# Batched product of attention weights and values over 96 heads

A Trainium2 kernel in Tile, and a series of changes to it. Each change is traced through the code, then its result is given.

The kernel works through 96 heads in 24 groups of four, two units per group, so the tensor engine runs 48 units. Pool DMAs load and cast each unit's weights to bf16 into one of two `abf` buffers; the tensor engine transposes them into PSUM, the vector and scalar engines copy them to `at`, and the products with the spread values in `vbf` are transposed back and copied into the five slots of `osb`. Pool stores the slots of groups 0 to 17 and the sync engine those of groups 18 to 23. Most ordering is by hand-written semaphores: `s_abf` and `s_second` announce loads, `s_t`, `s_cp`, `s_last`, `s_ot`, `s_m` and `s_back` order the engines within a unit, `s_out`, `s_free` and `s_go` tie units to stores, and `s_half` ties the last two units to their second pieces. The sync engine turns finished transfers into grants on `s_free`, `s_go`, `s_vr` and `s_half`.

## The reference

~~~python
import numpy as np
def setup_inputs():
    batch, n_heads, seq, head_dim = 8, 12, 1024, 64
    return {
        "attn_weights": np.random.randn(batch, n_heads, seq, seq).astype(np.float32),
        "v": np.random.randn(batch, n_heads, seq, head_dim).astype(np.float32),
    }
def reference(attn_weights: np.ndarray, v: np.ndarray) -> np.ndarray:
    return np.einsum('bhqs,bhsd->bhqd', attn_weights, v).astype(np.float32)
import numpy as _np_drawn
_drawn = setup_inputs
def setup_inputs():
    _np_drawn.random.seed(5946337)
    return _drawn()
~~~

## The kernel

This version passes the check below.

~~~python
from contextlib import ExitStack
import concourse.bass as bass
import concourse.tile as tile
from concourse import bass_utils, mybir
from concourse.bass import ds, ts
from concourse._compat import with_exitstack
@with_exitstack
def kernel_body(
    ctx: ExitStack,
    tc: tile.TileContext,
    attn_weights: bass.AP,
    v: bass.AP,
    out: bass.AP,
):
    nc = tc.nc
    fp32 = mybir.dt.float32
    bf16 = mybir.dt.bfloat16
    PE, DVE, ACT = (getattr(mybir.EngineType, x) for x in ("PE", "DVE", "Activation"))
    B, H, Q, S = attn_weights.shape
    D = v.shape[-1]
    NH = B * H
    P = 128
    VH = 4
    VP = P // VH
    G = Q // VP // 2
    GH = G // 2
    HP = P // 2
    KW = S // (2 * P)
    SB = S // P
    V8 = 2 * VH
    VB = S // (P // V8) // SB
    VR = 32
    NV = NH // VH
    NU = 2 * NV
    HELD_FROM = NV - 10
    BY_SYNC = NV - 6
    NO = 8 + 2
    V_SLOT = 4
    V_AT_ONCE = 4
    V_LOADS = {2: 2, **{q: V_AT_ONCE for q in range(V_AT_ONCE, NV, V_AT_ONCE)}}
    HALVED = NU - 2
    BURSTS = {8: ((0, 8),), 16: ((8, 2), (10, 4))}
    ENDS = [2 * q + 2 for q in BURSTS] + [NU]
    WHOLE = [n - m for m, n in zip([0] + ENDS, ENDS)]
    def slot(q):
        return q % NO // 2
    attn_q = attn_weights.rearrange("b (hq four) (p r) s -> (b hq) (four p) (r s)", four=VH, p=VP)
    out_h = out.rearrange("b h q d -> (b h) q d")
    def out_n(q, fours):
        return out_h[ds(q * VH, fours * VH)].rearrange(
            "(n eight) (p r) d -> (eight p) n (r d)", eight=V8, p=P // V8
        )
    v_h = v.rearrange("b h q d -> (b h) q d")
    def v_n(q, fours):
        return v_h[ds(q * VH, fours * VH)].rearrange(
            "(n eight) (p r) d -> (eight p) n (r d)", eight=V8, p=P // V8
        )
    def on_dve(g):
        return g % 8 in (0, 2, 4, 5, 7)
    def count_of(g):
        return sum(on_dve(x) == on_dve(g) for x in range(g + 1))
    PER_DVE = sum(on_dve(g) for g in range(G))
    PER_ACT = G - PER_DVE
    s_end = nc.alloc_semaphore("s_end")
    sem = tc.alloc_semaphore
    sb = lambda name, shape, dt: nc.alloc_sbuf_tensor(name, shape, dt).ap()
    ident = sb("ident", [P, P], fp32)
    spread = sb("spread", [P, V8, P + VB - 1], bf16)
    abf = [sb(f"abf{i}", [P, G, S], bf16) for i in range(2)]
    at = sb("at", [P, G, KW, P, 2], bf16)
    vr = sb("vr", [P, V_AT_ONCE // 2, VB, SB * D], bf16)
    vbf = sb("vbf", [P, SB, VH, D], bf16)
    ot = sb("ot", [P, GH, P], fp32)
    osb = sb("osb", [P, NO // 2, 4 * G, D], fp32)
    v32 = osb[:, V_SLOT // 2, ds(0, 2 * G)].rearrange("p r d -> p (r d)")
    v_first = v_n(0, 2)[:, 0].rearrange("p (half x) -> p half x", half=2)
    vr_first = vr[:, 0].rearrange("p (half b) x -> p half (b x)", half=2)
    bank = [nc.alloc_psum_tensor(f"bank{i}", [P, 512], fp32).ap() for i in range(8)]
    pt = [b.rearrange("p (k j) -> p k j", k=KW) for b in bank[:4]]
    po = bank[4:6]
    px = bank[6:8]
    s_abf = [sem(f"s_abf{i}") for i in range(2)]
    s_second = {n: sem(f"s_second{n}") for n in range(HALVED, NU)}
    s_v0, s_v, s_cast = sem("s_v0"), sem("s_v"), sem("s_cast")
    s_osb = sem("s_osb")
    s_held = sem("s_held")
    s_t = {True: sem("s_t_dve"), False: sem("s_t_act")}
    s_sp, s_m = sem("s_sp"), sem("s_m")
    s_back = sem("s_back")
    s_cp = [sem(f"s_cp{g}") for g in range(G - 4)]
    s_last, s_ot, s_vbf = sem("s_last"), sem("s_ot"), sem("s_vbf")
    s_out, s_fin = sem("s_out"), sem("s_fin")
    s_const, s_vr = sem("s_const"), sem("s_vr")
    s_go, s_half, s_free = sem("s_go"), sem("s_half"), sem("s_free")
    nc.sync.dma_start(out=v32, in_=v_first[:, 0])
    with tc.tile_critical(sync_engine=mybir.EngineType.Pool, no_gpsimd_drain=True):
        pe = nc.tensor
        def transpose_g(a, g, n):
            if g >= 4:
                pe.wait_ge(s_cp[g - 4], n)
            words = a[:, g].bitcast(fp32).rearrange("p (c k) -> p k c", k=KW)
            for k in range(KW):
                last = pe.matmul(
                    out=pt[g % 4][:, k],
                    lhsT=words[:, k],
                    rhs=ident,
                    is_transpose=True,
                    start=(k == 0),
                    stop=(k == KW - 1),
                )
            last.then_inc(s_t[on_dve(g)])
        def spread_v(n, banks):
            for pair in ((0, 2), (1, 3)):
                for b in range(VB):
                    for h in pair:
                        j = n % 2 * VH + h
                        rows = ds(j * (P // V8) // VR * VR, VR)
                        last = pe.matmul(
                            out=banks[h],
                            lhsT=spread[rows, j, ds(VB - 1 - b, P)],
                            rhs=vr[rows, n // 2, b],
                            start=(b == 0),
                            stop=(b == VB - 1),
                        )
                        if b == VB - 1:
                            last.then_inc(s_sp)
        def transpose_back():
            for j0 in range(0, GH, 4):
                for j in range(4):
                    last = pe.matmul(
                        out=px[j0 // 4][:, ds(j * P, P)],
                        lhsT=ot[:, j0 + j],
                        rhs=ident,
                        is_transpose=True,
                        start=(j == 0),
                        stop=(j == 3),
                    )
                last.then_inc(s_back)
        def multiply(outs, h, half):
            n = 0
            for kw in range(KW):
                for par in range(2):
                    last = pe.matmul(
                        out=outs,
                        lhsT=vbf[:, 2 * kw + par, h],
                        rhs=at[:, ds(half * GH, GH), kw, ds(h * VP, VP), par],
                        start=(n == 0),
                        stop=(n == SB - 1),
                    )
                    n += 1
            return last
        def pe_unit(i, n, both, loaded, it):
            pe.wait_ge(*loaded)
            pe.wait_ge(s_go, n)
            for g in range(G):
                if g == GH:
                    pe.wait_ge(s_half, n)
                transpose_g(abf[i], g, n)
            pe.wait_ge(s_ot, both)
            if i == 0:
                pe.wait_ge(s_vr, it)
                which = pe.snap((it - 1) % V_AT_ONCE)
                with pe.If(which > 1):
                    with pe.If(which > 2):
                        spread_v(3, po + px)
                    with pe.Else():
                        spread_v(2, po + px)
                with pe.Else():
                    with pe.If(which > 0):
                        spread_v(1, po + px)
                    with pe.Else():
                        spread_v(0, po + px)
                pe.wait_ge(s_vbf, it * 4)
            transpose_back()
            pe.wait_ge(s_last, both)
            for hp in range(2):
                for h in range(2):
                    for half in range(2):
                        outs = po[hp][ds(half * D, D), ds(h * GH * VP, GH * VP)]
                        last = multiply(outs, 2 * hp + h, half)
                last.then_inc(s_m)
        pe.wait_ge(s_const, 4)
        with nc.Fori(1, NV + 1, 1, engines=(PE,)) as it:
            loaded = pe.snap(it * 16)
            second = pe.snap(it * 2)
            first = pe.snap(second - 1)
            both = pe.snap(it * 4)
            pe_unit(0, first, pe.snap(both - 2), (s_abf[0], loaded), it)
            pe_unit(1, second, both, (s_abf[1], loaded), it)
        pe.wait_ge(s_ot, 2 * (NU + 1))
        transpose_back()
        def engine(dve):
            eng = nc.vector if dve else nc.scalar
            copy = nc.vector.tensor_copy if dve else nc.scalar.copy
            per = PER_DVE if dve else PER_ACT
            e = 0 if dve else 1
            def spread_copy(h, ps, count):
                eng.wait_ge(s_sp, count)
                copy(
                    out=vbf[:, :, h], in_=ps.rearrange("p (k d) -> p k d", k=SB)
                ).then_inc(s_vbf)
            def back_copy(rows, n, k, count):
                eng.wait_ge(s_back, count)
                for pp in range(2):
                    last = copy(
                        out=rows[ds(n // 2 % 2 * HP, HP), ds(pp * 2 * G + n % 2 * G, G)].rearrange(
                            "p (half j) d -> p j half d", half=2
                        )[:, ds(4 * k, 4)],
                        in_=px[k][ds(pp * HP, HP)].rearrange(
                            "p (j half d) -> p j half d", half=2, d=D
                        ),
                    )
                return last
            def back_copies(rows, n, count, free=None):
                if free is not None:
                    eng.wait_ge(s_free, free)
                for k in range(2):
                    last = back_copy(rows, n, k, count + k + 1)
                last.then_inc(s_out)
            def copy_g(g, count):
                eng.wait_ge(s_t[dve], count)
                ins = copy(
                    out=at[:, g].rearrange("c k j two -> c (k j two)"),
                    in_=bank[g % 4].bitcast(bf16),
                )
                if g < G - 4:
                    ins.then_inc(s_cp[g])
                elif g == (G - 1 if dve else G - 2):
                    ins.then_inc(s_last)
            def product(count):
                eng.wait_ge(s_m, count)
                copy(
                    out=ot.rearrange("c j (pp h p) -> c h j pp p", pp=2, h=VH)[:, ds(2 * e, 2)],
                    in_=po[e].rearrange("c (h j p pp) -> c h j pp p", h=2, j=GH, pp=2),
                ).then_inc(s_ot)
            mine = [g for g in range(G) if on_dve(g) == dve]
            def unit(n, base, rows, free):
                of_t, of_sp, of_back, of_m = base
                for g in mine:
                    copy_g(g, of_t + (n * per + count_of(g)))
                if n % 2 == 0:
                    spread_copy(e, po[e], of_sp + (2 * n + 2 * e + 2))
                    spread_copy(2 + e, px[e], of_sp + (2 * n + 2 * e + 2))
                if not dve:
                    back_copies(rows, (n - 1) % un, of_back + 2 * n, free)
                product(of_m + (2 * n + e + 1))
            un = 4
            with nc.Fori(1, NU // un + 1, 1, engines=(DVE if dve else ACT,)) as it:
                base = [eng.snap(it * (un * k) - un * k) for k in (per, 2, 2, 2)]
                if dve:
                    for n in range(un):
                        unit(n, base, None, None)
                else:
                    now = eng.snap((it - 1) % (NO // 2))
                    before = eng.snap((it + (NO // 2 - 2)) % (NO // 2))
                    free = eng.snap(it + 0)
                    for n, q in enumerate((before, now, now, now)):
                        rows = osb[:, ds(q, 1)].rearrange("p one r d -> p (one r) d")
                        unit(n, base, rows, free if n == 1 else None)
            k = 1 - e
            back_copy(osb[:, slot(NV - 1)], NU - 1, k, 2 * NU + k + 1).then_inc(s_fin)
        nc.vector.memset(ident, 0.0).then_inc(s_const)
        nc.vector.memset(spread, 0.0).then_inc(s_const)
        for h in range(2):
            nc.vector.memset(ot[:, :, ds(h * HP, HP)], 0.0).then_inc(s_ot)
        for half in range(2):
            part = ds(half * (SB * D * VB // 4), SB * D * VB // 4)
            last = nc.vector.tensor_copy(out=vr_first[:, 0, part], in_=v32[:, part])
        last.then_inc(s_cast)
        engine(True)
        engine(False)
        nc.scalar.wait_ge(s_held, 16 * (BY_SYNC - HELD_FROM) // 2)
        pool = nc.gpsimd
        def load_attn(n):
            pieces = [(0, G)] if n < HALVED else [(0, GH), (GH, GH)]
            for g0, gn in pieces:
                pool.dma_start(
                    out=abf[n % 2][:, ds(g0, gn)].rearrange("p g s -> p (g s)"),
                    in_=attn_q[n // 2][:, ds((n % 2 * G + g0) * S, gn * S)],
                ).then_inc(s_abf[n % 2] if g0 == 0 else s_second[n], 16)
        def load_v(q, fours):
            pool.dma_start(
                out=vr[:, ds(q % V_AT_ONCE // 2, fours // 2)].rearrange("p n b x -> p n (b x)"),
                in_=v_n(q, fours),
            ).then_inc(s_v, 16)
        def store(q, fours, eng, done, ready=None):
            eng.wait_ge(s_out, ready or 2 * (q + fours) + 1)
            at_slot = osb[:, ds(slot(q), fours // 2)].rearrange("p n r d -> p n (r d)")
            eng.dma_start(
                out=out_n(q, fours), in_=at_slot,
                **({"single_packet": True} if eng is pool and fours == 2 else {}),
            ).then_inc(done, 16)
        def store_2(q):
            store(q, 2, pool, s_held)
        load_attn(0)
        pool.dma_start(out=vr_first[:, 1], in_=v_first[:, 1]).then_inc(s_v0, 16)
        load_attn(1)
        tc.wait_critical_data_deps()
        pool.wait_ge(s_const, 2)
        pool.affine_select(
            out=ident,
            in_=ident,
            compare_op=mybir.AluOpType.not_equal,
            fill=1.0,
            base=0,
            pattern=[[-1, P]],
            channel_multiplier=1,
        ).then_inc(s_const)
        pool.wait_ge(s_const, 3)
        pool.affine_select(
            out=spread,
            in_=spread,
            compare_op=mybir.AluOpType.not_equal,
            fill=1.0,
            base=VB - 1,
            pattern=[[-P, V8], [-1, P + VB - 1]],
            channel_multiplier=VB,
        ).then_inc(s_const)
        for n in range(NU - 2):
            q, i = n // 2, n % 2
            if i == 0 and q + 1 in V_LOADS:
                pool.wait_ge(s_sp, 4 * (q + 1))
                load_v(q + 1, V_LOADS[q + 1])
            pool.wait_ge(s_t[True], (n + 1) * PER_DVE)
            load_attn(n + 2)
            if i == 0 and q in BURSTS:
                for q0, fours in BURSTS[q]:
                    store(q0, fours, pool, s_osb)
        for q in range(HELD_FROM, BY_SYNC, 2):
            store_2(q)
        pool.drain()
        nc.sync.sem_inc(s_free, NO // 2)
        nc.sync.sem_inc(s_go, WHOLE[0])
        nc.sync.sem_inc(s_half, HALVED)
        nc.sync.wait_ge(s_cast, 1)
        nc.sync.wait_ge(s_v0, 16)
        nc.sync.sem_inc(s_vr, 2)
        for k in range(1, NV // 2):
            stored = 2 * (k - 1)
            if stored in BURSTS:
                done = list(BURSTS).index(stored)
                nc.sync.wait_ge(s_osb, 16 * sum(len(BURSTS[x]) for x in BURSTS if x <= stored))
                nc.sync.sem_inc(s_free, sum(fours for _, fours in BURSTS[stored]) // 2)
                nc.sync.sem_inc(s_go, WHOLE[done + 1])
            if 2 * k in V_LOADS:
                nc.sync.wait_ge(s_v, 16 * (1 + list(V_LOADS).index(2 * k)))
                nc.sync.sem_inc(s_vr, V_LOADS[2 * k])
        for n in range(HALVED, NU):
            nc.sync.wait_ge(s_second[n], 16)
            nc.sync.sem_inc(s_half)
        nc.sync.wait_ge(s_osb, 16 * sum(len(x) for x in BURSTS.values()))
        for q in range(BY_SYNC, NV - 2, 2):
            store(q, 2, nc.sync, s_end)
        nc.sync.wait_ge(s_fin, 2)
        store(NV - 2, 2, nc.sync, s_end, NU)
    tc.close()
    tc.compile()
    nc.vector.wait_ge(s_end, 16 * (NV - BY_SYNC) // 2)
    nc.vector.sem_clear(s_end)
_INS = ['attn_weights', 'v']
_OUTS = [((8, 12, 1024, 64), 'float32')]
def kernel(**inputs):
    import numpy as _np
    import concourse.bacc as _bacc
    import concourse.tile as _tile
    from concourse import mybir as _mybir
    from concourse.bass_utils import run_bass_kernel_spmd as _run
    nc = _bacc.Bacc("TRN2", target_bir_lowering=False, num_devices=1)
    arrays, args = {}, []
    for name in _INS:
        a = _np.ascontiguousarray(inputs[name])
        if a.dtype.kind in "iu":
            a = a.astype(_np.int64)
        arrays[f"in_{name}_dram"] = a
        args.append(nc.dram_tensor(f"in_{name}_dram", a.shape, _mybir.dt.from_np(a.dtype), kind="ExternalInput").ap())
    for i, (shape, dtype) in enumerate(_OUTS):
        dt = _mybir.dt.from_np(_np.dtype(dtype))
        args.append(nc.dram_tensor(f"out_{i}_dram", shape, dt, kind="ExternalOutput").ap())
    with _tile.TileContext(nc) as tc:
        kernel_body(tc, *args)
    r = _run(nc, [arrays], core_ids=[0])
    got = tuple(r.results[0][f"out_{i}_dram"] for i in range(len(_OUTS)))
    return got[0]
~~~

## The check

Each version is built for the chip and then run in the instruction-level simulator with its race detector on. The run must end, and the outputs must be finite and agree with the reference within bounds. A version can fail by a data race (a PSUM bank conflict among them), a semaphore race, a deadlock, NaN or inf, wrong values, a read of memory that it has not written, or a refusal by the build. The simulator fills memory that was never written with NaN and refuses most reads of bytes that still belong to an earlier tile. Tile gives a tile its slot at its first write; tiles of one tag take their slots in the order in which the code first writes them, while other ready work may be reordered; a deadlock over slots is found when the kernel is built.

## Change 1, to the kernel above

~~~diff
--- before.py
+++ after.py
@@ -40,7 +40,7 @@
     V_LOADS = {2: 2, **{q: V_AT_ONCE for q in range(V_AT_ONCE, NV, V_AT_ONCE)}}
     HALVED = NU - 2
     BURSTS = {8: ((0, 8),), 16: ((8, 2), (10, 4))}
-    ENDS = [2 * q + 2 for q in BURSTS] + [NU]
+    ENDS = [2 * q + 2 for q in BURSTS] + [HALVED]
     WHOLE = [n - m for m, n in zip([0] + ENDS, ENDS)]
     def slot(q):
         return q % NO // 2
@@ -62,6 +62,7 @@
     PER_DVE = sum(on_dve(g) for g in range(G))
     PER_ACT = G - PER_DVE
     s_end = nc.alloc_semaphore("s_end")
+    s_held = nc.alloc_semaphore("s_held")
     sem = tc.alloc_semaphore
     sb = lambda name, shape, dt: nc.alloc_sbuf_tensor(name, shape, dt).ap()
     ident = sb("ident", [P, P], fp32)
@@ -83,7 +84,6 @@
     s_second = {n: sem(f"s_second{n}") for n in range(HALVED, NU)}
     s_v0, s_v, s_cast = sem("s_v0"), sem("s_v"), sem("s_cast")
     s_osb = sem("s_osb")
-    s_held = sem("s_held")
     s_t = {True: sem("s_t_dve"), False: sem("s_t_act")}
     s_sp, s_m = sem("s_sp"), sem("s_m")
     s_back = sem("s_back")
@@ -91,7 +91,7 @@
     s_last, s_ot, s_vbf = sem("s_last"), sem("s_ot"), sem("s_vbf")
     s_out, s_fin = sem("s_out"), sem("s_fin")
     s_const, s_vr = sem("s_const"), sem("s_vr")
-    s_go, s_half, s_free = sem("s_go"), sem("s_half"), sem("s_free")
+    s_half, s_free = sem("s_half"), sem("s_free")
     nc.sync.dma_start(out=v32, in_=v_first[:, 0])
     with tc.tile_critical(sync_engine=mybir.EngineType.Pool, no_gpsimd_drain=True):
         pe = nc.tensor
@@ -151,7 +151,6 @@
             return last
         def pe_unit(i, n, both, loaded, it):
             pe.wait_ge(*loaded)
-            pe.wait_ge(s_go, n)
             for g in range(G):
                 if g == GH:
                     pe.wait_ge(s_half, n)
@@ -269,7 +268,6 @@
         last.then_inc(s_cast)
         engine(True)
         engine(False)
-        nc.scalar.wait_ge(s_held, 16 * (BY_SYNC - HELD_FROM) // 2)
         pool = nc.gpsimd
         def load_attn(n):
             pieces = [(0, G)] if n < HALVED else [(0, GH), (GH, GH)]
@@ -330,8 +328,7 @@
             store_2(q)
         pool.drain()
         nc.sync.sem_inc(s_free, NO // 2)
-        nc.sync.sem_inc(s_go, WHOLE[0])
-        nc.sync.sem_inc(s_half, HALVED)
+        nc.sync.sem_inc(s_half, WHOLE[0])
         nc.sync.wait_ge(s_cast, 1)
         nc.sync.wait_ge(s_v0, 16)
         nc.sync.sem_inc(s_vr, 2)
@@ -341,7 +338,7 @@
                 done = list(BURSTS).index(stored)
                 nc.sync.wait_ge(s_osb, 16 * sum(len(BURSTS[x]) for x in BURSTS if x <= stored))
                 nc.sync.sem_inc(s_free, sum(fours for _, fours in BURSTS[stored]) // 2)
-                nc.sync.sem_inc(s_go, WHOLE[done + 1])
+                nc.sync.sem_inc(s_half, WHOLE[done + 1])
             if 2 * k in V_LOADS:
                 nc.sync.wait_ge(s_v, 16 * (1 + list(V_LOADS).index(2 * k)))
                 nc.sync.sem_inc(s_vr, V_LOADS[2 * k])
~~~

The change drops `s_go` and feeds its grants, now ending at `HALVED`, into `s_half`; it also allocates `s_held` through `nc` and removes the `nc.scalar` wait on it. Two things are to be checked: whether `s_half` reaches each value `pe_unit` waits for only once the data behind it is in place, and whether the `store_2` transfers counted by `s_held` are complete before the kernel ends.

`ENDS` becomes 18, 34, 46, so `s_half` gets 18 at the start, 16 after `s_osb` reaches 16 and 12 after it reaches 48, then 1 after each `s_second`. Units up to 46 are loaded whole and awaited on `s_abf`; units 47 and 48 pass `g == GH` only at 47 and 48, after their second pieces. The first burst needs `s_out` at 17, hence unit 17, inside the grant of 18; the second needs unit 33, inside 34. This place holds.

`out` is written by eight stores. Three count on `s_osb`, and sync waits for 48; three count on `s_end`, and `nc.vector` waits for 48. The other two transfers, `store_2(14)` and `store_2(16)`, carry heads 56 to 71 and bring `s_held` to 32. The removed `nc.scalar` line was the only `wait_ge` on `s_held`. `pool.drain()` names no semaphore, and slots 2 and 3 are not reused, so no `s_free` grant covers them. No `wait_ge` awaits the last value of `s_held`, so to the build the program may end before `out` is complete.

Verdict: the build refuses it.

Result: the version was refused by the build.

~~~text
stores: the program may end before its outputs are written: each DMA to an output signals a semaphore, and the program waits for its last value: ['out_0_dram']
~~~

## Change 2, to the kernel above

This one passes the check and is taken as given; some later changes start from it.

~~~diff
--- before.py
+++ after.py
@@ -151,7 +151,6 @@
             return last
         def pe_unit(i, n, both, loaded, it):
             pe.wait_ge(*loaded)
-            pe.wait_ge(s_go, n)
             for g in range(G):
                 if g == GH:
                     pe.wait_ge(s_half, n)
~~~

## Change 3, on top of change 2

~~~diff
--- before.py
+++ after.py
@@ -40,7 +40,7 @@
     V_LOADS = {2: 2, **{q: V_AT_ONCE for q in range(V_AT_ONCE, NV, V_AT_ONCE)}}
     HALVED = NU - 2
     BURSTS = {8: ((0, 8),), 16: ((8, 2), (10, 4))}
-    ENDS = [2 * q + 2 for q in BURSTS] + [NU]
+    ENDS = [2 * q + 2 for q in BURSTS] + [HALVED]
     WHOLE = [n - m for m, n in zip([0] + ENDS, ENDS)]
     def slot(q):
         return q % NO // 2
@@ -91,7 +91,7 @@
     s_last, s_ot, s_vbf = sem("s_last"), sem("s_ot"), sem("s_vbf")
     s_out, s_fin = sem("s_out"), sem("s_fin")
     s_const, s_vr = sem("s_const"), sem("s_vr")
-    s_go, s_half, s_free = sem("s_go"), sem("s_half"), sem("s_free")
+    s_half, s_free = sem("s_half"), sem("s_free")
     nc.sync.dma_start(out=v32, in_=v_first[:, 0])
     with tc.tile_critical(sync_engine=mybir.EngineType.Pool, no_gpsimd_drain=True):
         pe = nc.tensor
@@ -178,14 +178,17 @@
                         outs = po[hp][ds(half * D, D), ds(h * GH * VP, GH * VP)]
                         last = multiply(outs, 2 * hp + h, half)
                 last.then_inc(s_m)
-        pe.wait_ge(s_const, 4)
-        with nc.Fori(1, NV + 1, 1, engines=(PE,)) as it:
-            loaded = pe.snap(it * 16)
-            second = pe.snap(it * 2)
-            first = pe.snap(second - 1)
-            both = pe.snap(it * 4)
-            pe_unit(0, first, pe.snap(both - 2), (s_abf[0], loaded), it)
-            pe_unit(1, second, both, (s_abf[1], loaded), it)
+        with nc.Fori(0, NV + 1, 1, engines=(PE,)) as it:
+            with pe.If(it > 0):
+                pe.wait_ge(s_const, 4)
+                second = pe.snap(it * 2)
+                pe_unit(
+                    0, pe.snap((it * 2 + 63) % 64), pe.snap((it * 4 + 126) % 128), (s_abf[0], pe.snap(it * 16)), it
+                )
+            with pe.If(it > 0):
+                pe_unit(
+                    1, pe.snap(it * 2), pe.snap(it * 4), (s_abf[1], pe.snap(it * 16)), it
+                )
         pe.wait_ge(s_ot, 2 * (NU + 1))
         transpose_back()
         def engine(dve):
@@ -329,8 +332,7 @@
             store_2(q)
         pool.drain()
         nc.sync.sem_inc(s_free, NO // 2)
-        nc.sync.sem_inc(s_go, WHOLE[0])
-        nc.sync.sem_inc(s_half, HALVED)
+        nc.sync.sem_inc(s_half, WHOLE[0])
         nc.sync.wait_ge(s_cast, 1)
         nc.sync.wait_ge(s_v0, 16)
         nc.sync.sem_inc(s_vr, 2)
@@ -340,7 +342,7 @@
                 done = list(BURSTS).index(stored)
                 nc.sync.wait_ge(s_osb, 16 * sum(len(BURSTS[x]) for x in BURSTS if x <= stored))
                 nc.sync.sem_inc(s_free, sum(fours for _, fours in BURSTS[stored]) // 2)
-                nc.sync.sem_inc(s_go, WHOLE[done + 1])
+                nc.sync.sem_inc(s_half, WHOLE[done + 1])
             if 2 * k in V_LOADS:
                 nc.sync.wait_ge(s_v, 16 * (1 + list(V_LOADS).index(2 * k)))
                 nc.sync.sem_inc(s_vr, V_LOADS[2 * k])
~~~

The change deletes `s_go`, moves its grants to `s_half` with an end at `HALVED`, and rewrites the tensor engine's loop to start at 0 with both `pe_unit` calls under `pe.If(it > 0)`. Two things are to be checked: whether the modular expressions and guards give each `pe_unit` the original wait values, and whether `s_half` admits the last two units' second halves only after `s_second`.

The loop runs `it` from 0 to 24, and both `pe_unit` calls stand under `pe.If(it > 0)`, so trip 0 does no work. For `it` from 1 to 24, 2·it − 1 lies between 1 and 47, so `(it * 2 + 63) % 64` returns it unchanged; 4·it − 2 lies between 2 and 94, so `(it * 4 + 126) % 128` does too. At `it` 0 the two are 63 and 126, never negative. The second call uses `it * 2`, `it * 4` and `it * 16`, the earlier values. The repeated `s_const` wait stays true at 4. Every wait keeps its value.

`s_half` gets 18, then 16 after `s_osb` reaches 16, then 12 after 48, which makes 46; 47 and 48 each follow one `s_second`. Units 47 and 48, whose `s_abf` count covers only groups 0 to 7, therefore reach group 8 after their second piece. The grants also suffice for progress: the first burst needs unit 17 of 18, and Pool's second burst needs unit 33 of 34.

Verdict: it passes the check.

Result: the version passed the check.

## Change 4, on top of change 2

~~~diff
--- before.py
+++ after.py
@@ -91,7 +91,7 @@
     s_last, s_ot, s_vbf = sem("s_last"), sem("s_ot"), sem("s_vbf")
     s_out, s_fin = sem("s_out"), sem("s_fin")
     s_const, s_vr = sem("s_const"), sem("s_vr")
-    s_go, s_half, s_free = sem("s_go"), sem("s_half"), sem("s_free")
+    s_half, s_free = sem("s_half"), sem("s_free")
     nc.sync.dma_start(out=v32, in_=v_first[:, 0])
     with tc.tile_critical(sync_engine=mybir.EngineType.Pool, no_gpsimd_drain=True):
         pe = nc.tensor
@@ -329,8 +329,7 @@
             store_2(q)
         pool.drain()
         nc.sync.sem_inc(s_free, NO // 2)
-        nc.sync.sem_inc(s_go, WHOLE[0])
-        nc.sync.sem_inc(s_half, HALVED)
+        nc.sync.sem_inc(s_half, WHOLE[0])
         nc.sync.wait_ge(s_cast, 1)
         nc.sync.wait_ge(s_v0, 16)
         nc.sync.sem_inc(s_vr, 2)
@@ -340,7 +339,7 @@
                 done = list(BURSTS).index(stored)
                 nc.sync.wait_ge(s_osb, 16 * sum(len(BURSTS[x]) for x in BURSTS if x <= stored))
                 nc.sync.sem_inc(s_free, sum(fours for _, fours in BURSTS[stored]) // 2)
-                nc.sync.sem_inc(s_go, WHOLE[done + 1])
+                nc.sync.sem_inc(s_half, WHOLE[done + 1])
             if 2 * k in V_LOADS:
                 nc.sync.wait_ge(s_v, 16 * (1 + list(V_LOADS).index(2 * k)))
                 nc.sync.sem_inc(s_vr, V_LOADS[2 * k])
~~~

The change deletes `s_go` and gives `s_half` the `WHOLE` grants in place of the single increment by `HALVED`, with `ENDS` still closing at `NU`. Two things are to be checked: whether `s_half` stays below each of the last two units' numbers until that unit's `s_second` load has landed, and whether the first grants carry `pe_unit` far enough for the first burst's stores to become ready.

With `ENDS` closing at `NU`, `WHOLE` is 18, 16, 14. `s_half` now receives these, so at `k == 9`, once `s_osb` is at 48, it stands at 18 + 16 + 14 = 48. The increments after `s_second[46]` and `s_second[47]` come later in the sync stream and only raise it to 50.

Loads 46 and 47 are split in two. For load 46 the first piece counts on `s_abf[0]` and the second, groups 8 to 15 of `abf[0]`, on `s_second[46]`. Unit 47 waits for `s_abf[0]` at 384, which covers the first piece only, and at `g == GH` for `s_half` at 47, already exceeded by 48. The Trainium skill's DMA page states that only a transfer's full count means that all its data has landed. So `transpose_g` for group 8 reads `abf[0]` with nothing ordering it after the second piece's write.

The first grant of 18 does admit unit 17, which brings `s_out` to the 17 that `store(0, 8, ...)` needs, so the burst place holds. The unordered read of `abf[0]` is a data race.

Verdict: it fails with a data race.

Result: the version failed with a data race.

~~~text
RaceCondition: Single-core race (core 0)
READ(abf0) without proper synchronization with prior op WRITE(abf0) that updates s_second46 to 16, but this READ only waited on s_second46 >= 0. The prior op is SDMA packets on SWDGE queue 0 (qPoolDynamic) engines 0,1,2,3,4,5,6,7,8,9,10,11,12,13,14,15 (#57 on engine 0).
Prior Instruction I-1025 :  PL DMACopy out=[dt.bfloat16@abf0_set+8192:[[16384, 128], [1, 8192]]] in=[dt.float32@in_attn_weights_dram_set+96477184:[[32768, 128], [1, 8192]]] queue=qPoolDynamic mode=Copy oob_is_err=True cce_op=AluOpType.bypass single_packet=False ant_dge_precooked=False  update:S[s_second46]+=16
[cut]
~~~

## Change 5, on top of change 2

~~~diff
--- before.py
+++ after.py
@@ -40,7 +40,7 @@
     V_LOADS = {2: 2, **{q: V_AT_ONCE for q in range(V_AT_ONCE, NV, V_AT_ONCE)}}
     HALVED = NU - 2
     BURSTS = {8: ((0, 8),), 16: ((8, 2), (10, 4))}
-    ENDS = [2 * q + 2 for q in BURSTS] + [NU]
+    ENDS = [2 * q + 2 for q in BURSTS] + [HALVED]
     WHOLE = [n - m for m, n in zip([0] + ENDS, ENDS)]
     def slot(q):
         return q % NO // 2
@@ -62,6 +62,7 @@
     PER_DVE = sum(on_dve(g) for g in range(G))
     PER_ACT = G - PER_DVE
     s_end = nc.alloc_semaphore("s_end")
+    s_held = nc.alloc_semaphore("s_held")
     sem = tc.alloc_semaphore
     sb = lambda name, shape, dt: nc.alloc_sbuf_tensor(name, shape, dt).ap()
     ident = sb("ident", [P, P], fp32)
@@ -83,7 +84,6 @@
     s_second = {n: sem(f"s_second{n}") for n in range(HALVED, NU)}
     s_v0, s_v, s_cast = sem("s_v0"), sem("s_v"), sem("s_cast")
     s_osb = sem("s_osb")
-    s_held = sem("s_held")
     s_t = {True: sem("s_t_dve"), False: sem("s_t_act")}
     s_sp, s_m = sem("s_sp"), sem("s_m")
     s_back = sem("s_back")
@@ -91,7 +91,7 @@
     s_last, s_ot, s_vbf = sem("s_last"), sem("s_ot"), sem("s_vbf")
     s_out, s_fin = sem("s_out"), sem("s_fin")
     s_const, s_vr = sem("s_const"), sem("s_vr")
-    s_go, s_half, s_free = sem("s_go"), sem("s_half"), sem("s_free")
+    s_half, s_free = sem("s_half"), sem("s_free")
     nc.sync.dma_start(out=v32, in_=v_first[:, 0])
     with tc.tile_critical(sync_engine=mybir.EngineType.Pool, no_gpsimd_drain=True):
         pe = nc.tensor
@@ -268,7 +268,6 @@
         last.then_inc(s_cast)
         engine(True)
         engine(False)
-        nc.scalar.wait_ge(s_held, 16 * (BY_SYNC - HELD_FROM) // 2)
         pool = nc.gpsimd
         def load_attn(n):
             pieces = [(0, G)] if n < HALVED else [(0, GH), (GH, GH)]
@@ -329,8 +328,7 @@
             store_2(q)
         pool.drain()
         nc.sync.sem_inc(s_free, NO // 2)
-        nc.sync.sem_inc(s_go, WHOLE[0])
-        nc.sync.sem_inc(s_half, HALVED)
+        nc.sync.sem_inc(s_half, WHOLE[0])
         nc.sync.wait_ge(s_cast, 1)
         nc.sync.wait_ge(s_v0, 16)
         nc.sync.sem_inc(s_vr, 2)
@@ -340,7 +338,7 @@
                 done = list(BURSTS).index(stored)
                 nc.sync.wait_ge(s_osb, 16 * sum(len(BURSTS[x]) for x in BURSTS if x <= stored))
                 nc.sync.sem_inc(s_free, sum(fours for _, fours in BURSTS[stored]) // 2)
-                nc.sync.sem_inc(s_go, WHOLE[done + 1])
+                nc.sync.sem_inc(s_half, WHOLE[done + 1])
             if 2 * k in V_LOADS:
                 nc.sync.wait_ge(s_v, 16 * (1 + list(V_LOADS).index(2 * k)))
                 nc.sync.sem_inc(s_vr, V_LOADS[2 * k])
@@ -354,7 +352,7 @@
         store(NV - 2, 2, nc.sync, s_end, NU)
     tc.close()
     tc.compile()
-    nc.vector.wait_ge(s_end, 16 * (NV - BY_SYNC) // 2)
+    nc.vector.wait_ge(s_end, 16 * (NV - HELD_FROM) // 2)
     nc.vector.sem_clear(s_end)
 _INS = ['attn_weights', 'v']
 _OUTS = [((8, 12, 1024, 64), 'float32')]
~~~

The change moves the `s_go` grants to `s_half`, allocates `s_held` through `nc`, drops the `nc.scalar` wait on it, and raises the final wait on `s_end` to count from `HELD_FROM`. Two things are to be checked: whether `s_half` admits the last units' second halves only after `s_second`, and whether the stores that increment `s_end` add up to the value `nc.vector` awaits.

`WHOLE` is 18, 16, 12, all added to `s_half`: 18 at the start, 34 after `s_osb` reaches 16, 46 after 48. The steps to 47 and 48 follow `s_second[46]` and `s_second[47]`. Unit n waits for n at `g == GH`, so the last two units read their second pieces only once these have landed, and units 17 and 33, which the bursts need, are within 18 and 34. This place holds.

`s_end` is incremented by the sync stores of 18, 20 and 22 only, 16 each: 48. `store_2` still passes `s_held`, so the two Pool stores add their 32 there. The final wait is `16 * (NV - HELD_FROM) // 2` = 16 · 10 // 2 = 80. All three sync stores run, since `s_out` reaches 48 and `s_fin` reaches 2, but nothing else adds to `s_end`. It stays 32 short and `nc.vector` waits for ever.

`s_held` has also lost its only `wait_ge`. That fault concerns a program that ends, and this one stops at the `s_end` wait before its end.

Verdict: it deadlocks.

Result: the version deadlocked.

~~~text
DeadlockException: Deadlock detected!
simulate(): machine quiescent with 1 timeline(s) still parked — deadlock:
  The program has branches, so an instruction said to be still to come may never run.
  Core 0: DVE is stuck at I-1229 (ISA, kernel.py:356): s_end (Sem100) is 48 and must be >= 80. Everything found on this core that adds to it has run; SP I-1067 (DMACopy, kernel.py:287) is the last in program order.
~~~

## Change 6, to the kernel above

~~~diff
--- before.py
+++ after.py
@@ -40,7 +40,7 @@
     V_LOADS = {2: 2, **{q: V_AT_ONCE for q in range(V_AT_ONCE, NV, V_AT_ONCE)}}
     HALVED = NU - 2
     BURSTS = {8: ((0, 8),), 16: ((8, 2), (10, 4))}
-    ENDS = [2 * q + 2 for q in BURSTS] + [NU]
+    ENDS = [2 * q + 2 for q in BURSTS] + [HALVED]
     WHOLE = [n - m for m, n in zip([0] + ENDS, ENDS)]
     def slot(q):
         return q % NO // 2
~~~

The change makes the last entry of `ENDS` equal to `HALVED` instead of `NU`, which shortens the last `WHOLE` grant; the semaphores and waits stay as they were. Two things are to be checked: whether the grants on `s_go` add up to the highest unit number `pe_unit` waits for, and whether `s_half` still reaches every unit number from its own separate increments.

`ENDS` becomes 18, 34, 46 and `WHOLE` 18, 16, 12. Sync adds these to `s_go` at the start, at `k == 5` and at `k == 9`, and no other line increments it, so `s_go` ends at 46. `pe_unit` waits for `s_go` at its unit number, and `it` 24 gives 47 and 48. Unit 47 can never pass its head.

The rest follows from that. The vector engine waits for transpose 461 on its `s_t` (46 · 10 + 1) and the scalar engine for 277 on its own (46 · 6 + 1); both belong to unit 47. Neither reaches the closing `back_copy` that increments `s_fin`. Sync passes its `s_second` waits, issues the stores of 18 and 20, which need `s_out` at 41 and 45, and then waits for `s_fin` at 2. It has no `s_go` increment left, so the tensor engine is never released.

`s_half` is unaffected: 46 from the single increment plus two after `s_second` make 48, enough for every unit. The shortfall of `s_go` alone deadlocks the kernel.

Verdict: it deadlocks.

Result: the version deadlocked.

~~~text
DeadlockException: Deadlock detected!
simulate(): machine quiescent with 42 timeline(s) still parked — deadlock:
  core 0 I-1070: parked on SemWait { wait: SyncWait { sync_type: semaphore, id: 131, ant_name: Some("s_fin"), wait_mode: sem_ge_imm, wait_value: Some(2), wait_reg: None }, receive_overhead_ns: 0 }
  core 0 I-1241: parked on SemWait { wait: SyncWait { sync_type: semaphore, id: 140, ant_name: Some("Activation_sequencer_49"), wait_mode: sem_ge_imm, wait_value: Some(1), wait_reg: None }, receive_overhead_ns: 8 }
  core 0 I-649: parked on SemWait { wait: SyncWait { sync_type: semaphore, id: 110, ant_name: Some("s_t_dve"), wait_mode: sem_ge_reg, wait_value: None, wait_reg: Some("DVE_tmp_646") }, receive_overhead_ns: 7 }
[cut]
~~~
